# Two-layer block: pooled and gated-recurrent mixing, convolution, feed-forward and normalisation

A Trainium2 kernel in raw Bass for eight cores, and a series of changes to it. Each change is traced through the code, then its result is given.

The kernel processes 2048 prompt tokens in two halves of 1024, with 16 sample tokens appended to the second half. Python generators act as threads that yield `Op` objects, and `Sched` places these into one instruction stream per engine when the kernel is built. `WAIT` events and the `TAKE` and `GRAB` pools decide the order in which operations are emitted and which slot, bank or page each one uses, but they add no semaphore wait. The semaphore waits come from the `Buf` objects that each `Op` lists as reads and writes. Most weights pass through a six-slot `ring`, scratch data through 27 pages of `arena`, and matmul results through eight PSUM banks, while `hT` and `mixT` hold the normalised and mixed activations.

## The inputs

The reference program's inputs, by name, type and shape, before any split over the cores:

~~~text
x_prompt: float32 [8, 2048, 1024]
x_sample: float32 [128, 1, 1024]
state_pool: float32 [1, 128, 15, 256]
state_hgrn: float32 [1, 128, 6, 128, 128]
state_conv: float32 [1, 128, 2, 1024]
norm_mix: float32 [2, 1024]
norm_mlp: float32 [2, 1024]
norm_final: float32 [1024]
even_w_in: float32 [1, 1024, 3328]
pool_w: float32 [1, 4, 64, 64]
pool_scale: float32 [1, 256]
hgrn_lb_logits: float32 [3, 768]
hgrn_gain: float32 [1, 768]
even_w_out: float32 [1, 1024, 1024]
odd_w_in: float32 [1, 1024, 3072]
conv_w: float32 [1, 3, 1024]
odd_w_out: float32 [1, 1024, 1024]
ff_w1: float32 [2, 1024, 4096]
ff_w2: float32 [2, 4096, 1024]
~~~

## The kernel

This version passes the check below. Parts that the changes do not touch are left out, as marked.

~~~python
import numpy as np
import ml_dtypes
from contextlib import ExitStack
from collections import deque
import concourse.bass as bass
import concourse.mybir as mybir
from concourse.bass_utils import run_bass_kernel_spmd
F32 = mybir.dt.float32
BF16 = mybir.dt.bfloat16
AF = mybir.ActivationFunctionType
ALU = mybir.AluOpType
AX = mybir.AxisListType
NT = 2048
NSMP = 16
NTOK = NT + NSMP
EPS = 1e-6
NSLOT = 6
NPAGE = 27
SPLIT = 1024
NXC = NTOK - SPLIT
PGW = 528
SAME_ENGINE_SYNC = True
EMBED_WAITS = True
U_HEAD = 0
U_POOL = 6
U_WO = 7
U_FF0 = 9
U_CONV = 25
U_OO = 33
U_FF1 = 35
NU = 51
class Buf:
    __slots__ = ("name", "w", "r", "wt", "rt")
    def __init__(self, name):
        self.name = name
        self.w = None
        self.r = {}
        self.wt = 0.0
        self.rt = 0.0
class DSem:
    def __init__(self, h):
        self.h = h
        self.count = 0
class Prog:
    ENG = ("sp", "act", "dve", "pool", "pe")
    def __init__(self):
        self.streams = {e: [] for e in self.ENG}
        self.seq = {e: 0 for e in self.ENG}
        self.waited = {e: {} for e in self.ENG}
        self.esem = {}
        self.dsems = []
# ... lines 52 to 64 left out
        def add(tok):
            if tok is None:
                return
            if tok[0] == "e":
                if tok[1] == eng and (eng == "pe" or not SAME_ENGINE_SYNC):
                    return
                k = ("e", tok[1])
            else:
                k = ("d", id(tok[1]))
            if self.waited[eng].get(k, 0) >= tok[2]:
                return
            if k not in need or need[k][2] < tok[2]:
                need[k] = tok
# ... lines 78 to 122 left out
class Op:
    __slots__ = ("eng", "fn", "reads", "writes", "multi", "dsem", "occ", "dur", "lat", "tab", "nbytes")
    def __init__(self, eng, fn, reads, writes, multi=False, dsem=None, occ=0.1, dur=0.1, lat=0.12, tab=None, nbytes=0):
        self.eng = eng
        self.fn = fn
        self.reads = Prog._flat(reads)
        self.writes = Prog._flat(writes)
        self.multi = multi
        self.dsem = dsem
        self.occ = occ
        self.dur = dur
        self.lat = lat
        self.tab = tab
        self.nbytes = nbytes
class Thread:
    __slots__ = ("gen", "prio", "name", "pend", "block", "done", "jit")
    def __init__(self, gen, prio, name):
        self.gen = gen
        self.prio = prio
        self.name = name
        self.pend = None
        self.block = None
        self.done = False
class Pool:
    def __init__(self, items):
        self.items = deque(items)
    def put(self, *xs):
        for x in xs:
            self.items.append(x)
class Pages:
    def __init__(self, n, bufs, main):
        self.used = [False] * n
        self.bufs = bufs
        self.main = main
        self.retired = False
# ... lines 158 to 178 left out
        return got
    def put(self, start, k=1):
        for i in range(start, start + k):
            assert self.used[i]
            self.used[i] = False
class Sched:
    PRIO_W = 0.006
    TAB = 1.3
    TABW = 0.6
    JIT = 0
    PRI = {'norma': 0, 'frontA': 6.4, 'add': 9.3, 'pools': 10.8, 'normy': 40.2, 'cchain': 38.2, 'normc': 0, 'normz': 0.9, 'poolA': 0, 'ff': 32.0, 'normb': 4.3, 'relu': 0, 'dense': 29.8, 'normd': 4.6, 'backB': 0, 'normp': 7.6, 'poolB': 2.8}
    SEED = 652144
    DMA_RATE = {"sp": 265e3, "act": 200e3, "pool": 280e3}
    def __init__(self, prog):
        self.prog = prog
        self.free = {e: 0.0 for e in Prog.ENG}
        self.tab = None
        self.dma_free = 0.0
        self.threads = []
        self.ev = set()
        self.rng = self.SEED
    def spawn(self, gen, prio, name=""):
        prio = self.PRI.get(name.rstrip("0123456789_"), prio)
        th = Thread(gen, prio, name)
        self.threads.append(th)
        self.step(th, None)
# ... lines 205 to 300 left out
def build():
    nc = bass.Bass("TRN2", target_bir_lowering=False)
    def din(name, shape, dt=F32):
        return nc.dram_tensor(name, shape, dt, kind="ExternalInput").ap()
    def dout(name, shape, dt=F32):
        return nc.dram_tensor(name, shape, dt, kind="ExternalOutput").ap()
# ... lines 307 to 324 left out
    P = Prog()
    S = Sched(P)
    EV = S.ev
    with ExitStack() as es:
        E = es.enter_context
        def sb(name, shape, dt=F32):
            return E(nc.sbuf_tensor(name, shape, dt))
# ... lines 332 to 346 left out
        pst = [E(nc.psum_tensor(f"pp{i}", [128, 512], F32)) for i in range(8)]
# ... lines 348 to 360 left out
        for e in Prog.ENG:
            P.esem[e] = E(nc.semaphore(f"es_{e}"))
        def new_dsem(name):
            d = DSem(E(nc.semaphore(name)))
# ... lines 365 to 372 left out
        misc_ptr = [0]
        def misc():
            d = misc_ds[misc_ptr[0] % len(misc_ds)]
            misc_ptr[0] += 1
            return d
        block = E(nc.Block())
        HT = [[(0, 384), (384, 768)], [(768, 1280), (1280, 1664), (1664, 2048)]]
        DT = [[(0, 384), (384, 768)], [(768, 1200), (1200, 1632), (1632, 2064)]]
        if SPLIT == 1024:
            HT = [[(0, 512), (512, 1024)], [(1024, 1536), (1536, 2048)]]
            DT = [[(0, 512), (512, 1024)], [(1024, 1376), (1376, 1728), (1728, 2064)]]
        HTALL = HT[0] + HT[1]
        TCUT = 1952
        ORG = [0, SPLIT]
        NOV = 8 if SPLIT + PGW <= NXC else 0
        cuts = sorted({sum(HT[0][0]) // 2} | {v for part in HT + DT for ab in part for v in ab} | {NT, NTOK, 432 if SPLIT == 768 else 512})
        TB = cuts
        XB = sorted({sum(HT[0][0]) // 2} | {v - ORG[hf] for hf in range(2) for ab in DT[hf] for v in ab} | {SPLIT, NT - SPLIT, NXC, TCUT - SPLIT})
# ... lines 391 to 393 left out
        def segs(bounds, a, b):
            return [i for i in range(len(bounds) - 1) if bounds[i] < b and bounds[i + 1] > a]
        def bx(c, a, b):
            return [Bx_[c][i] for i in segs(XB, a, b)] + (B_pg[NPAGE + c] if b > SPLIT and NOV else [])
        def bh(c, a, b):
            return [Bh_[c][i] for i in segs(TB, a, b)]
        def bhall(a, b):
            return [x for c in range(8) for x in bh(c, a, b)]
        def bm(c, a, b):
            return [Bm_[c][i] for i in segs(TB, a, b)]
# ... lines 404 to 415 left out
        B_V = [Buf(f"V{i}") for i in range(6)]
# ... lines 417 to 425 left out
        TABS = {AF.Exp: "e", AF.Ln: "e", AF.Sigmoid: "s"}
        def ACT(out, in_, func, R, W, scale=1.0, bias=0.0, accum=None):
            def f(e):
                if accum is None:
                    return e.activation(out=out, in_=in_, func=func, bias=bias, scale=scale)
                return e.activation(out=out, in_=in_, func=func, bias=bias, scale=scale, accum_out=accum)
            d = 0.19 + ncols(out) / 1200.0
            if not isinstance(scale, float):
                d += 0.093
            if not isinstance(bias, float):
                d += 0.093
            if accum is not None:
                d += 0.19
            return Op("act", f, R, W, multi=accum is not None, occ=d - 0.07, dur=d, tab=TABS.get(func))
        def dcost(n, rate, over=0.16):
            return over + n / 960.0 / rate
        def TT(out, in0, in1, op, R, W, eng="dve"):
            fast = out.dtype == BF16 and in0.dtype == BF16 and in1.dtype == BF16 and not (isps(in0) or isps(in1))
            d = dcost(ncols(out), 2 if fast else 1)
            if eng == "pool":
                d = 0.35 + ncols(out) / 520.0
                W = list(W) + [B_poolser]
            return Op(eng, lambda e: e.tensor_tensor(out=out, in0=in0, in1=in1, op=op), R, W, occ=d, dur=d)
        def TS(out, in0, s1, op0, R, W, s2=None, op1=None, eng="dve"):
# ... lines 450 to 454 left out
            if eng == "pool":
                d = 0.35 + ncols(out) / 520.0
                W = list(W) + [B_poolser]
            return Op(eng, f, R, W, occ=d, dur=d)
        def STT(out, in0, scalar, in1, op0, op1, R, W):
            d = dcost(ncols(out), 1, 0.21)
            return Op("dve", lambda e: e.scalar_tensor_tensor(out=out, in0=in0, scalar=scalar, in1=in1,
                                                              op0=op0, op1=op1), R, W, occ=d, dur=d)
# ... lines 463 to 468 left out
        def SCAN(out, d0, d1, initial, R, W):
            d = 0.2 + ncols(out) / 480.0
            return Op("dve", lambda e: e.tensor_tensor_scan(out=out, data0=d0, data1=d1, initial=initial,
                                                            op0=ALU.add, op1=ALU.add), R, W, occ=d, dur=d)
        def MMG(mms, R, W, passes=1):
            def f(e):
                ins = None
                for (o, l, r, s, t) in mms:
                    ins = e.matmul(o, l, r, start=s, stop=t)
                return ins
            d = passes * sum(max(ncols(o) / 2400.0 + 0.0035, 0.03) for (o, l, r, s, t) in mms) + 0.01
            return Op("pe", f, R, W, multi=True, occ=d, dur=d, lat=0.22)
        def TRG(trs, R, W):
# ... lines 482 to 487 left out
            return Op("pe", f, R, W, multi=True, occ=d, dur=d, lat=0.22)
        def DMA(q, dsem, pairs, R, W, nbytes, **kw):
            fns = [(lambda e, o=o, i=i: e.dma_start(out=o, in_=i, **kw)) for (o, i) in pairs]
            return Op(q, fns, R, W, dsem=dsem, occ=0.55 * len(pairs), nbytes=nbytes)
        def pgf(p, n=512, o=0):
            if p >= NPAGE:
                return x_sb[:, p - NPAGE, SPLIT + o:SPLIT + o + n]
            return arena[:, p * PGW + o:p * PGW + o + n]
        def pgh(p, hi):
            return pgf(p, 256, 256 * hi).bitcast(BF16)
        def pgb(p, n=1):
            return [B_pg[i] for i in range(p, p + n)]
        PS = Pool(range(8))
        HB0 = 8
        POOLPOS = 3
        XGATE = 0
        HB1 = 4
        RING = Pool(range(NSLOT))
        PAGES = Pages(NPAGE + NOV, B_pg, NPAGE)
        bank = lambda k: pst[k][:, :]
        bank_bf = lambda k: pst[k][:, :].bitcast(BF16)
        def WAIT(*keys):
            return ("wait", keys)
        def TAKE(pool, n=1):
            return ("take", pool, n)
        def GRAB(*sizes):
            return ("grab", PAGES, list(sizes))
        loaded = {}
        gate_x1 = []
        unit_cols = {u: 4096 for u in range(NU)}
        unit_cols[U_POOL] = 2048
        for c in range(8):
            unit_cols[U_CONV + c] = 3072
        Q_HEAD = Pool(range(NSLOT))
        Q_HEAD1 = Pool(range(3))
        Q_DENSE = Pool(range(4))
        def g_load(seq, quota, gates={}):
            for key, u in seq:
                after_ = ()
                if key == ("P", 0) or key[:3] == ("W", 0, 0):
                    tl, nr = (mixT, 2) if key[0] == "P" else (hT, 4)
                    r0 = 0 if key[0] == "P" else 4 * key[3]
                    yield DMA("pool", new_dsem(f"ds_side{len(loaded)}{key[0]}"),
                              [(tl[:, r0 + i:r0 + i + 2, SPLIT:NT], wst[u, :, i * 1024:(i + 2) * 1024].rearrange("p (r n) -> p r n", r=2))
                               for i in range(0, nr, 2)], (),
                              [x for r in range(r0, r0 + nr) for x in (bm if nr == 2 else bh)(r, SPLIT, NT)], nbytes=nr * 1024 * 512)
                    loaded[key] = -1
                    EV.add(("ld", key))
                    continue
                yield TAKE(quota)
                (s,) = yield TAKE(RING)
                pairs = []
                st = 1024 if key == ("H", 0, 0) else 2048
                for c0 in range(0, unit_cols[u], st):
                    c1 = min(c0 + st, unit_cols[u])
                    pairs.append((ring[:, s, c0:c1], wst[u, :, c0:c1]))
                if key[0] == "H":
                    for i, pr in enumerate(pairs):
                        k = st // 1024
                        if key in gates:
                            g_ = gates[key][min(i * k // 2, len(gates[key]) - 1)]
                            yield WAIT(g_[0])
                            after_ = g_[1]
                        if key == ("H", 0, 5):
                            gate_x1.extend(B_ring[s])
                        yield DMA("pool", ring_ds[s][i * k], [pr], after_, B_ring[s][i * k:(i + 1) * k], nbytes=st * 512)
                else:
                    yield DMA("pool", ring_ds[s][0], pairs, after_, B_ring[s], nbytes=unit_cols[u] * 512)
                loaded[key] = s
                EV.add(("ld", key))
        def release(key, quota):
            s = loaded.pop(key)
            if s < 0:
                return
            RING.put(s)
            quota.put(0)
# ... lines 564 to 590 left out
        OML, NOML = 6, 12
        def g_norm(n, a, b, xap, xbf, final=False, seng="dve"):
            N = b - a
# ... lines 594 to 635 left out
        def g_norm_tail(n, a, b, xap, xbf, seng):
            N = b - a
            e = min(b, NT) - a
            NXG = 3
# ... lines 640 to 643 left out
            BO = [Buf(f"yo{c}") for c in range(8)]
            yield MEMSET(yo[:, 0, 0:1], 0.0, pgb(pO, -(-8 * N // PGW)) + BO)
            for c in range(8):
# ... lines 647 to 653 left out
                if c == 5:
                    (pk,) = yield TAKE(PS)
                if c >= 5:
                    yield MMG([(bank(pk)[:, 0:N], onesf, acc if c == 5 else s_, c == 5, c == 7)], (BA_ if c == 5 else Bs_) + [B_const], [B_ps[pk]], passes=4)
            lt, Bl, rs, Br = pgf(pS[0], N), pgb(pS[0]), pgf(pR, N), pgb(pR)
            yield ACT(lt, bank(pk)[:, 0:N], AF.Ln, [B_ps[pk]], Bl, scale=1.0 / 1024, bias=EPS)
            PS.put(pk)
            yield ACT(rs, lt, AF.Exp, Bl, Br, scale=-0.5)
            if b > NT:
                s3 = pgf(pS[1], 128).rearrange("p (c t) -> p c t", t=16)
                xs3 = x_sb[:, :, NT - SPLIT:NXC]
                yield TT(s3, xs3, rs[:, e:N].unsqueeze(1).broadcast_to([128, 8, 16]), ALU.mult, [x for c in range(8) for x in xbf(c)] + Br, pgb(pS[1]))
                yield TT(s3, s3, gfin.unsqueeze(2).broadcast_to([128, 8, 16]), ALU.mult, pgb(pS[1]) + [B_const], pgb(pS[1]))
                yield DMA("sp", misc(), [(ys, s3)], pgb(pS[1]), (), nbytes=65536)
            for i in range(4):
                for c, eng in ((1 + i, "pool"), ((0, 4, 5, 6)[i], "dve")):
                    if eng == "pool" and i < NXG:
                        yield TT(yo[:, c, 0:e], pgf(pX[i], e), rs[:, 0:e], ALU.mult, pgb(pX[i]) + Br, [BO[c]], eng="pool")
                    elif eng == "dve":
                        yield STT(yo[:, c, 0:e], xap(c)[:, 0:e], gfin[:, c:c + 1], rs[:, 0:e], ALU.mult, ALU.mult, xbf(c) + Br + [B_const], [BO[c]])
            yield STT(yo[:, 7, 0:e], xap(7)[:, 0:e], gfin[:, 7:8], rs[:, 0:e], ALU.mult, ALU.mult, xbf(7) + Br + [B_const], [BO[7]])
            for i, cs in enumerate(((0, 1), (4, 5), (2, 3), (6, 7))):
                yield DMA(("sp", "act")[i % 2 if b > NT else 0], y_ds[y_ptr[0] % len(y_ds)],
                          [(yp[:, cs[0]:cs[1] + 1, a:a + e], yo[:, cs[0]:cs[1] + 1, 0:e])], [BO[c] for c in cs], (), nbytes=e * 1024)
                y_ptr[0] += 1
        def xloc(half, a, b):
            o = ORG[half]
            return (lambda c: x_sb[:, c, a - o:b - o]), (lambda c: bx(c, a - o, b - o))
        def g_x0():
            for t, (a, b) in enumerate(HT[0]):
                m = (a + b) // 2
                for i, (u, v) in enumerate([(a, m), (m, b)] if t == 0 else [(a, b)]):
                    nq = 2 if t == 0 else 4
                    if t == 1:
                        yield WAIT(("ld", ("H", 0, 1)), ("hT", 0, 0))
                    for q in range(nq):
                        cs = slice(8 // nq * q, 8 // nq * (q + 1))
                        src = xp0[:, i, cs, :] if t == 0 else xp[:, cs, u:v]
                        yield DMA("sp", x_ds[x_ptr[0]], [(x_sb[:, cs, u:v], src)], [B_ring[loaded[("H", 0, 1)]]] if t == 1 and q == 0 else (),
                                  [x for c in range(cs.start, cs.stop) for x in bx(c, u, v)], nbytes=4096 // nq * (v - u))
                        x_ptr[0] += 1
                        for c in range(cs.start, cs.stop):
                            EV.add(("x", 0, u, c))
                        EV.add(("xl", u, q))
                    if t == 0:
                        S.spawn(g_normx(u, v), 0, f"normp{u}")
                    else:
                        S.spawn(g_norm(0, u, v, *xloc(0, u, v)), 5, f"normx{u}")
        def g_normx(a, b):
            N = b - a
            if a > 0:
                yield WAIT(("hT", 0, 0))
            xap, xbf = xloc(0, a, b)
            pA, pS, pT = yield GRAB(1, 1, 1)
            acc = [(pgf(pA, N, 256 * i), [B_pg[pA][i]]) for i in range(2)]
            sq = [(pgf(p, N, 256 * i), [B_pg[p][i]]) for p in (pS, pT) for i in range(2)]
            (pk,) = yield TAKE(PS)
            for q in range(2):
                A, BA = acc[q]
                for i in range(4):
                    c = 4 * q + i
                    if i == 1:
                        yield TT(A, xap(c), xap(c), ALU.mult, xbf(c), BA)
                    else:
                        s_, Bs_ = sq[i]
                        yield ACT(s_, xap(c), AF.Square, xbf(c), Bs_)
                        if i == 2:
                            yield TT(A, A, sq[0][0], ALU.add, BA + sq[0][1], BA)
                        if i >= 2:
                            yield TT(A, A, s_, ALU.add, BA + Bs_, BA)
                yield MMG([(bank(pk)[:, 0:N], onesf, A, q == 0, q == 1)], BA + [B_const], [B_ps[pk]], passes=4)
            (lt, Bl), (rs, Br) = sq[0], sq[1]
            yield ACT(lt, bank(pk)[:, 0:N], AF.Ln, [B_ps[pk]], Bl, scale=1.0 / 1024, bias=EPS)
            PS.put(pk)
            yield ACT(rs, lt, AF.Exp, Bl, Br, scale=-0.5)
            for c in range(8):
                yield STT(hT[:, c, a:b], xap(c), gcols[:, c:c + 1], rs, ALU.mult, ALU.mult, xbf(c) + Br + [B_const], bh(c, a, b))
                if c == 0:
                    EV.add(("hT", 0, a, "s"))
            EV.add(("hT", 0, a))
            for p in (pA, pS, pT):
                PAGES.put(p)
        x_ptr = [0]
        def g_x1():
            yield WAIT(("front", 5, 1), ("poolp", 0))
            prev = None
            for (a, b) in HT[1]:
                if prev is not None:
                    yield WAIT(("hT", 0, prev))
                prev = a
                ap = mixT[:, :, SPLIT:NT].bitcast(F32)[:, :, 0:b - a]
                for q in range(4):
                    yield DMA("sp", stg_ds[q], [(ap[:, 2 * q:2 * q + 2, :], xp[:, 2 * q:2 * q + 2, a:b])], gate_x1,
                              bm(2 * q, SPLIT, NT) + bm(2 * q + 1, SPLIT, NT), nbytes=1024 * (b - a))
                    EV.add(("x", 0, a, 2 * q))
                    EV.add(("x", 0, a, 2 * q + 1))
                yield WAIT(("op_done", 0, 0))
                S.spawn(g_norm(0, a, b, lambda c, ap=ap: ap[:, c, :], lambda c: bm(c, SPLIT, NT), seng="pool"), 60, f"normy{a}")
            S.spawn(g_norm0_s(), 61, "norm0_s")
        def g_norm0_s():
            pX, pS = yield GRAB(1, 1)
            xv, BX = pgf(pX, 128), pgb(pX)
            sv, BS = pgf(pS, 128), pgb(pS)
            st = pgf(pS, 384)
            ssum, lt, rs = st[:, 128:144], st[:, 144:160], st[:, 160:176]
            yield DMA("sp", misc(), [(xv, xs)], (), BX, nbytes=65536)
            yield TT(sv, xv, xv, ALU.mult, BX, BS)
            yield Op("dve", lambda e: e.tensor_reduce(out=ssum, in_=sv.rearrange("p (c t) -> p t c", t=16), axis=AX.X, op=ALU.add),
                     BS, BS, occ=0.3, dur=0.3)
            (pk,) = yield TAKE(PS)
            yield MMG([(bank(pk)[:, 0:16], onesf, ssum, True, True)], BS + [B_const], [B_ps[pk]], passes=4)
            yield ACT(lt, bank(pk)[:, 0:16], AF.Ln, [B_ps[pk]], BS, scale=1.0 / 1024, bias=EPS)
            PS.put(pk)
            yield ACT(rs, lt, AF.Exp, BS, BS, scale=-0.5)
            x3 = xv.rearrange("p (c t) -> p c t", t=16)
            s3 = sv.rearrange("p (c t) -> p c t", t=16)
            yield TT(s3, x3, rs.unsqueeze(1).broadcast_to([128, 8, 16]), ALU.mult, BX + BS, BS)
            yield TT(hT[:, :, NT:NTOK], s3, gcols[:, 0:8].unsqueeze(2).broadcast_to([128, 8, 16]), ALU.mult,
                     BS + [B_const], bhall(NT, NTOK))
            PAGES.put(pX)
            PAGES.put(pS)
            EV.add(("hT", 0, NT))
# ... lines 776 to 778 left out
        NPREM = -(-8 * (SPLIT - XS0 - XS1) // PGW)
# ... lines 780 to 808 left out
        Q_HB = Pool(range(HB0))
        def htake(half, n=1):
            yield TAKE(Q_HB, n)
            got = yield TAKE(PS, n)
            return got
        def hput(k):
            PS.put(k)
            Q_HB.put(0)
# ... lines 817 to 819 left out
        def g_front(h, t):
            half = int(t >= len(HT[0]))
            T0, T1 = HTALL[t]
            L = T1 - T0
# ... lines 824 to 832 left out
            tk = slice(T0, T1)
            def Wr(r, kc):
                return ring[:, sl, r * 1024 + kc * 128:r * 1024 + kc * 128 + 128]
            def proj(k, r, a, b, W):
                return MMG([(bank(k)[:, a - T0:b - T0], Wr(r, kc), hT[:, kc, a:b], kc == 0, kc == 7) for kc in range(8)],
                           [B_ring[sl][r]] + bhall(a, b), W)
            def proji(k, a, b, W):
                return MMG([(bank(k)[:, j - T0:j - T0 + 128], hT[:, kc, j:j + 128], Wr(1, kc), kc == 0, kc == 7)
                            for j in range(a, b, 128) for kc in range(8)], [B_ring[sl][1]] + bhall(a, b), W)
            first = (h, t) == (0, 0)
            if first:
                Tm = mids[1]
                kf, ki, kg = yield from htake(half, 3)
                Bx2 = {k: [Buf(f"fh{k}_{i}") for i in range(2)] for k in (kf, ki, kg)}
                yield WAIT(("hT", 0, T0, "s"))
                for kc in range(8):
                    yield MMG([(bank(kf)[:, 0:Tm - T0], Wr(0, kc), hT[:, kc, T0:Tm], kc == 0, kc == 7)],
                              [B_ring[sl][0]] + bh(kc, T0, Tm), [B_ps[kf], Bx2[kf][0]])
                yield proji(ki, T0, Tm, [B_ps[ki], Bx2[ki][0]])
                yield proj(kg, 2, T0, Tm, [B_ps[kg], Bx2[kg][0]])
                yield WAIT(("hT", 0, Tm))
                yield proj(kf, 0, Tm, T1, [B_ps[kf], Bx2[kf][1]])
            else:
                (kf,) = yield from htake(half)
                if (h, t) == (0, 0):
                    for kc in range(8):
                        yield MMG([(bank(kf)[:, 0:L], Wr(0, kc), hT[:, kc, T0:T1], kc == 0, kc == 7)],
                                  [B_ring[sl][0]] + bh(kc, T0, T1), [B_ps[kf]])
                else:
                    yield proj(kf, 0, T0, T1, [B_ps[kf]])
            yield ACT(s1, bank(kf)[:, 0:L], AF.Sigmoid, [B_ps[kf]], Bs1, scale=-1.0)
            hput(kf)
            if first:
                yield proji(ki, Tm, T1, [B_ps[ki], Bx2[ki][1]])
            else:
                (ki,) = yield from htake(half)
                yield proji(ki, T0, T1, [B_ps[ki]])
            yield ACT(sgi, bank(ki)[:, 0:L], AF.Sigmoid, [B_ps[ki]], Bsgi)
            yield TT(vtok, bank(ki)[:, 0:L], sgi, ALU.mult, [B_ps[ki]] + Bsgi, Bv)
            hput(ki)
            PAGES.put(p3)
            if first:
                yield proj(kg, 2, Tm, T1, [B_ps[kg], Bx2[kg][1]])
            else:
                (kg,) = yield from htake(half)
                yield proj(kg, 2, T0, T1, [B_ps[kg]])
            yield ACT(sg, bank(kg)[:, 0:L], AF.Sigmoid, [B_ps[kg]], Bsg)
            hput(kg)
            gst[(h, t)] = (p1, p2)
            EV.add(("front", h, t))
        def g_back(h, t):
            half = int(t >= len(HT[0]))
            T0, T1 = HTALL[t]
            L = T1 - T0
# ... lines 887 to 903 left out
            G = Gx[:, 1:L + 1]
# ... lines 905 to 914 left out
            M = gsm[:, h, 0:nj + 1]
# ... lines 916 to 942 left out
            PAGES.put(p1)
            yield ACT(cc, ce, AF.Exp, Bce, Bcc)
            (kp, ks) = yield from htake(half, 2)
            yield TRG([(bank_bf(kp)[:, j * 128:(j + 1) * 128], kd[:, j * 128:(j + 1) * 128], identb) for j in range(nj)],
                      Bkd + [B_cbig], [B_ps[kp]])
            yield MMG([(bank(ks)[:, j * 128:(j + 1) * 128], kd[:, j * 128:(j + 1) * 128], qd[:, j * 128:(j + 1) * 128], True, True)
                       for j in range(nj)], Bq + Bkd, [B_ps[ks]])
            yield ACT(kt, bank_bf(kp)[:, 0:L], AF.Copy, [B_ps[kp]], Bkt)
            hput(kp)
            yield TT(sm.rearrange("p (j t) -> p j t", t=128), bank(ks)[:, 0:L].rearrange("p (j t) -> p j t", t=128),
                     maskT.unsqueeze(1).broadcast_to([128, nj, 128]), ALU.mult, [B_ps[ks], B_cbig], Bsm)
            hput(ks)
            if t > 0:
                yield WAIT(("V", h, t - 1))
            (kd_, ko) = yield from htake(half, 2)
            yield MMG([(bank(kd_)[:, j * 128:(j + 1) * 128], kt[:, j * 128:(j + 1) * 128], vtok[:, j * 128:(j + 1) * 128], True, True)
                       for j in range(nj)], Bv + Bkt, [B_ps[kd_]])
            cc3 = cc.unsqueeze(2).broadcast_to([128, nj, 128])
            Spb3 = Spb.rearrange("p (j v) -> p j v", v=128)
            yield TT(Spb3[:, 0:1, :], Vc[:, h:h + 1, :], cc3[:, 0:1, :], ALU.mult, [B_V[h]] + Bcc + Blf[0][1:], BSpj[0], eng="pool")
            Vin, BVin = Vc[:, h, :], [B_V[h]]
            for j in range(nj):
                Vout, BVout = (V3[:, j, :], BVj[j]) if j < nj - 1 else (Vc[:, h, :], [B_V[h]])
                yield STT(Vout, Vin, cc[:, j:j + 1], bank(kd_)[:, j * 128:(j + 1) * 128], ALU.mult, ALU.add,
                          BVin + Bcc + [B_ps[kd_]] + BG, BVout)
                Vin, BVin = Vout, BVout
                if j == nj - 2:
                    yield TT(Spb3[:, 1:nj, :], V3[:, 0:nj - 1, :], cc3[:, 1:nj, :], ALU.mult, BVj + BG + Bcc, BSpj[1:], eng="pool")
            for j in range(nj):
                yield MMG([(bank(ko)[:, j * 128:(j + 1) * 128], Spb[:, j * 128:(j + 1) * 128], qd[:, j * 128:(j + 1) * 128], True, False),
                           (bank(ko)[:, j * 128:(j + 1) * 128], vtok[:, j * 128:(j + 1) * 128], sm[:, j * 128:(j + 1) * 128], False, True)],
                          BSpj[j] + Bv + Bq + Bsm, [B_ps[ko]])
            hput(kd_)
            PAGES.put(pg[1])
            PAGES.put(pg[4])
            PAGES.put(pg[5])
            EV.add(("V", h, t))
            yield ACT(osq, bank(ko)[:, 0:L], AF.Square, [B_ps[ko]], Bosq)
            (km,) = yield from htake(half)
            yield MMG([(bank(km)[:, 0:L], onesb, osq, True, True)], Bosq + [B_cbig], [B_ps[km]])
            yield ACT(rstd, bank(km)[:, 0:L], AF.Ln, [B_ps[km]], Brstd, bias=EPS)
            hput(km)
            yield ACT(rstd, rstd, AF.Exp, Brstd, Brstd, scale=-0.5)
            yield TT(t1, bank(ko)[:, 0:L], rstd, ALU.mult, [B_ps[ko]] + Brstd, Bt1)
            hput(ko)
            if T0 >= SPLIT:
                yield WAIT(("hT", 0, HT[1][-1][0]))
            yield STT(mixT[:, 2 + h, tk], t1, gaincol[:, h:h + 1], sg, ALU.mult, ALU.mult,
                      Bt1 + Bsg + [B_const], bm(2 + h, T0, T1))
            EV.add(("mix", 2 + h, t))
            PAGES.put(p2)
# ... lines 994 to 1006 left out
        def g_head_sample(h, sl):
# ... lines 1008 to 1013 left out
            PB = pgb(pg[0], 4)
# ... lines 1015 to 1046 left out
            BPV = pgb(pg[1])
# ... lines 1048 to 1061 left out
            BPS = pgb(pg[2])
# ... lines 1063 to 1071 left out
            (km,) = yield TAKE(PS)
            yield MMG([(bank(km)[:, 0:16], onesb, osq_s, True, True)], Bs + [B_cbig], [B_ps[km]])
            yield ACT(rs_s, bank(km)[:, 0:16], AF.Ln, [B_ps[km]], Bs, bias=EPS)
            PS.put(km)
            yield ACT(rs_s, rs_s, AF.Exp, Bs, Bs, scale=-0.5)
            yield TT(t1_s, oT, rs_s, ALU.mult, [B_ps[ko]] + Bs, Bs)
            PS.put(ko)
            yield STT(mixT[:, 2 + h, NT:NTOK], t1_s, gaincol[:, h:h + 1], sgT, ALU.mult, ALU.mult,
                      Bs + [B_const], bm(2 + h, NT, NTOK))
            EV.add(("mix", 2 + h, "s"))
            PAGES.put(pg[0], 4)
            for p in pg[1:]:
                PAGES.put(p)
        Q_BACK = Pool(range(4))
        Q_FRONT = Pool(range(4))
        def g_fronts():
            for t in range(len(HT[0])):
                for h in range(6):
                    (q,) = yield TAKE(Q_FRONT)
                    S.spawn(g_frontq(h, t, q, 0), 6, f"frontA{h}_{t}")
            for half in range(1, 2):
                for hp in range(3):
                    for t, h in [(t, 2 * hp + i) for t in range(half * len(HT[0]), len(HT[half]) + half * len(HT[0])) for i in range(2)]:
                        (q,) = yield TAKE(Q_FRONT)
                        S.spawn(g_frontq(h, t, q, half), 6 if half == 0 else 14, f"front{"AB"[half]}{h}_{t}")
        def g_frontq(h, t, q, half):
            yield from g_front(h, t)
            S.spawn(g_backq(h, t, q), 4 + h + 6 * t if half == 0 else 14, f"back{"AB"[half]}{h}_{t}")
        def g_backq(h, t, q):
            yield from g_back(h, t)
            Q_FRONT.put(q)
            ndone[0] += 1
            if ndone[0] == 6 * len(HTALL):
                EV.add("heads_done")
                Q_DENSE.put(0, 0)
        ndone = [0]
        def g_pool(half, c, sl):
            pgs = yield GRAB(1, 1, 1, 1, 1, 1) if c == 1 else GRAB(1, 1, 1, 1, 1)
            ue, A_, B_ = (pgf(pgs[i], 528) for i in range(3))
            Bu, BA, BB = (pgb(pgs[i]) for i in range(3))
            dbf, Bd = pgh(pgs[3], 0), pgb(pgs[3])
            fx, Bfx = pgf(pgs[4])[:, 0:16], pgb(pgs[4])
            if c == 1:
                C_, BC = pgf(pgs[5], 528), pgb(pgs[5])
            else:
                C_, BC = B_, BB
            for (a, b) in HT[half]:
                tk = slice(a, b)
                L = b - a
                yield WAIT(*[("hT", 0, m) for m in ([a, (a + b) // 2] if a == 0 else [a])])
                (ku,) = yield TAKE(PS)
                def wp(kc):
                    j = kc * 256 + c * 128
                    if sl < 0:
# ... lines 1126 to 1212 left out
        NPAIR = 4
        def htiles(a, b):
            out = [t for t in range(len(HTALL)) if HTALL[t][0] < b and HTALL[t][1] > a]
            return out + (["s"] if b > NT else [])
        def g_add(half, c, a, b, pk, ev, src=None):
            o = ORG[half]
            if src is None:
# ... lines 1220 to 1232 left out
        def g_outproj(half, layer, n):
            kA, kB = ("W", half, layer, 0), ("W", half, layer, 1)
            yield WAIT(("ld", kA), ("ld", kB))
            sl = (loaded[kA], loaded[kB])
            for (a, b) in DT[half]:
                if layer == 0 and half == 1:
                    yield WAIT("retired")
                if layer == 0:
                    yield WAIT(*[("mix", c, t) for c in range(8) for t in htiles(a, b)])
                else:
                    yield WAIT(*[("cmix", c, a) for c in range(8)])
                S.spawn(g_norm(n, a, b, *xloc(half, a, b)), 3, f"norm{"zabcd"[n]}{a}")
                for c in range(8):
                    src = None
                    if layer == 0 and half == 1:
                        yield WAIT(("xr", c), *[("yo", ta, c) for (ta, tb) in DT[0] if ta < b - SPLIT and tb > a - SPLIT])
                        lim = 2 * SPLIT
                        if b > lim:
                            yield WAIT("xr2")
                        if a < lim:
                            src = []
                            for (u, v, ap, bf) in ((0, XS0, xstage(c)[:, 0:XS0], bh(c, SPLIT, DT[1][1][1])),
                                                   (XS0, XS0 + XS1, xstage(c)[:, XS0:XS0 + XS1], bh(c, SPLIT + 2 * XS0, NTOK)),
                                                   (XS0 + XS1, SPLIT, xst["prem"][:, c, :], pgb(xst["p"], NPREM)),
                                                   (SPLIT, NXC, x_sb[:, c, SPLIT:NXC], [])):
                                lo, hi = max(u + SPLIT, a), min(v + SPLIT, b)
                                if lo < hi:
                                    src.append((lo, hi, ap[:, lo - SPLIT - u:hi - SPLIT - u], bf))
                    (pk,) = yield TAKE(PS)
                    m = c % 4
                    def wo(kc):
                        j = kc * 512 + m * 128
                        if sl[0] < 0:
                            return hT[:, 4 * (c // 4) + j // 1024, SPLIT + j % 1024:SPLIT + j % 1024 + 128]
                        return ring[:, sl[c // 4], j:j + 128]
                    BW = [x for r in range(4) for x in bh(4 * (c // 4) + r, SPLIT, NT)] if sl[0] < 0 else [B_ring[sl[c // 4]]]
                    yield MMG([(bank(pk)[:, 0:b - a], wo(kc), mixT[:, kc, a:b], kc == 0, kc == 7) for kc in range(8)],
                              [x for kc in range(8) for x in bm(kc, a, b)] + BW, [B_ps[pk]])
                    EV.add(("op0", half))
                    S.spawn(g_add(half, c, a, b, pk, ("x", n, a, c), src), 1, "add")
            release(kA, Q_DENSE)
            release(kB, Q_DENSE)
            if (half, layer) == (0, 0):
                HID[0].put(2, 3)
            EV.add(("op_done", half, layer))
        HID = [Pool(range(2)), Pool(range(8))]
# ... lines 1279 to 1295 left out
        def g_ff1(half, layer):
            n_in = 1 if layer == 0 else 3
            for p in range(NPAIR):
                ss = (2 * p, 2 * p + 1)
                for (a, b) in DT[half]:
                    N = b - a
                    for s in ss:
                        key = ("F1", half, layer, s)
                        yield WAIT(("hT", n_in, a), ("ld", key))
                        sl = loaded[key]
                        (k,) = yield TAKE(HID[half])
                        hid_of[(half, layer, s, a)] = k
                        for n in range(4):
                            (pk,) = yield TAKE(PS)
                            yield MMG([(bank(pk)[:, 0:N], ring[:, sl, kc * 512 + n * 128:kc * 512 + (n + 1) * 128],
                                        hT[:, kc, a:b], kc == 0, kc == 7) for kc in range(8)],
                                      [B_ring[sl]] + bhall(a, b), [B_ps[pk]])
                            S.spawn(g_relu(half, layer, s, a, n, k, N, pk), 1, "relu")
                for s in ss:
                    release(("F1", half, layer, s), Q_DENSE)
        def g_ff2(half, layer, n_after):
            for p in range(NPAIR):
# ... lines 1318 to 1325 left out
                for (ta, a, b) in tiles:
                    N = b - a
# ... lines 1328 to 1351 left out
        def g_conv_chain(half, c):
# ... lines 1353 to 1361 left out
            for (a, b) in DT[half]:
                N = b - a
# ... lines 1364 to 1402 left out
        def g_conv(half):
# ... lines 1404 to 1410 left out
            for (c, (a, b)) in seq:
                    key = ("C", half, c)
                    yield WAIT(("ld", key), ("hT", 2, a))
                    sl = loaded[key]
                    if a == DT[half][0][0]:
                        S.spawn(g_conv_chain(half, c), 2, f"cchain{c}")
                    for i_, off in enumerate((128, 256, 0)):
                        (pk,) = yield TAKE(PS)
                        yield MMG([(bank(pk)[:, 0:b - a], ring[:, sl, k8 * 384 + off:k8 * 384 + off + 128], hT[:, k8, a:b], k8 == 0, k8 == 7)
                                   for k8 in range(8)], [B_ring[sl]] + bhall(a, b), [B_ps[pk]])
                        cbank[(c, a, i_)] = pk
                        EV.add(("cmm", c, a, i_))
                    if (a, b) == DT[half][-1]:
                        release(key, Q_DENSE)
        def g_dense(half):
            if half == 0:
                S.spawn(g_outproj(0, 0, 1), 19, "op")
            else:
                yield from g_outproj(1, 0, 1)
            S.spawn(g_ff1(half, 0), 22, "ff1")
            yield from g_ff2(half, 0, 2)
            yield from g_conv(half)
            yield from g_outproj(half, 1, 3)
            S.spawn(g_ff1(half, 1), 22, "ff1")
            yield from g_ff2(half, 1, 4)
            EV.add(("dense", half))
        def g_denses():
            yield from g_dense(0)
            yield from g_dense(1)
        def dense_seq(half):
            out = [(("W", half, 0, i), U_WO + i) for i in range(2)] if half else []
            for s in range(8):
                out.append((("F1", half, 0, s), U_FF0 + 2 * s))
                if s % 2:
                    out += [(("F2", half, 0, s - 1 + i), U_FF0 + 2 * (s - 1 + i) + 1) for i in range(2)]
            out += [(("C", half, c), U_CONV + c) for c in range(8)]
            out += [(("W", half, 1, i), U_OO + i) for i in range(2)]
            for s in range(8):
                out.append((("F1", half, 1, s), U_FF1 + 2 * s))
                if s % 2:
                    out += [(("F2", half, 1, s - 1 + i), U_FF1 + 2 * (s - 1 + i) + 1) for i in range(2)]
            return out
        def head_seq(half):
            hs = [(("H", half, h), U_HEAD + h) for h in range(6)]
            hs.insert(POOLPOS if half == 0 else 6, (("P", half), U_POOL))
            if half == 0:
                hs += [(("W", 0, 0, i), U_WO + i) for i in range(2)]
            return hs
        def g_dense_load():
            yield WAIT(("ld", ("H", 0, 5)))
            yield from g_load(dense_seq(0) + dense_seq(1), Q_DENSE)
        S.spawn(g_load(head_seq(0), Q_HEAD, {
            ("H", 0, 0): [(("xl", 0, 1), bx(7, 0, 256)), (("xl", 256, 1), bx(7, 256, 512))], ("H", 0, 2): [(("xl", 512, 3), bx(7, 512, 1024))]}), 40, "hload")
        def g_hload1():
            yield WAIT(("ld", ("F1", 0, 0, 0)))
            yield from g_load(head_seq(1), Q_HEAD1)
        S.spawn(g_hload1(), 43, "hload1")
        S.spawn(g_x0(), 41, "x0")
        S.spawn(g_const(), 0, "const")
        S.spawn(g_dense_load(), 42, "dload")
        S.spawn(g_fronts(), 6, "fronts")
        S.spawn(g_hbq(), 0, "hbq")
        S.spawn(g_pools(0), 7, "pools0")
        S.spawn(g_x1(), 50, "x1")
        S.spawn(g_x1r(), 30, "x1r")
        S.spawn(g_denses(), 20, "dense")
        def g_pools1():
            yield WAIT(("op0", 0))
# ... lines 1479 to 1482 left out
        def make_body(name, final=False):
            def body(eng):
                for waits, fn, inc in P.streams[name]:
                    embed = None
                    if EMBED_WAITS and inc is True and waits:
                        embed = waits[-1]
                        waits = waits[:-1]
# ... lines 1490 to 1506 left out
KC_COLS = 524
# ... lines 1508 to 1535 left out
_NC_CACHE = {}
def kernel(x_prompt, x_sample, state_pool, state_hgrn, state_conv, norm_mix, norm_mlp, norm_final,
# ... lines 1538 to 1589 left out
    R = res.results
    S = lambda a: np.ascontiguousarray(a, dtype=np.float32)
# ... lines 1592 to 1604 left out
~~~

## The check

Each version is built for the chip and then run in the instruction-level simulator with its race detector on. The run must end, and the outputs must be finite and agree with the reference within bounds. A version can fail by a data race (a PSUM bank conflict among them), a semaphore race, a deadlock, NaN or inf, wrong values, a read of memory that it has not written, or a refusal by the build. The simulator fills memory that was never written with NaN and refuses most reads of bytes that still belong to an earlier tile.

## Change 1, to the kernel above

~~~diff
--- before.py
+++ after.py
@@ -182,12 +182,12 @@
             assert self.used[i]
             self.used[i] = False
 class Sched:
-    PRIO_W = 0.006
+    PRIO_W = 0.003
     TAB = 1.3
     TABW = 0.6
-    JIT = 0
-    PRI = {'norma': 0, 'frontA': 6.4, 'add': 9.3, 'pools': 10.8, 'normy': 40.2, 'cchain': 38.2, 'normc': 0, 'normz': 0.9, 'poolA': 0, 'ff': 32.0, 'normb': 4.3, 'relu': 0, 'dense': 29.8, 'normd': 4.6, 'backB': 0, 'normp': 7.6, 'poolB': 2.8}
-    SEED = 652144
+    JIT = 0.0
+    PRI = {'norma': 0, 'frontA': 6.4, 'add': 0, 'pools': 10.8, 'normy': 52.5, 'cchain': 25.7, 'normc': 0, 'normz': 4.2, 'poolA': 3.1, 'ff': 37.1, 'normb': 4.2, 'relu': 0}
+    SEED = 718428
     DMA_RATE = {"sp": 265e3, "act": 200e3, "pool": 280e3}
     def __init__(self, prog):
         self.prog = prog
@@ -501,7 +501,7 @@
         HB0 = 8
         POOLPOS = 3
         XGATE = 0
-        HB1 = 4
+        HB1 = 3
         RING = Pool(range(NSLOT))
         PAGES = Pages(NPAGE + NOV, B_pg, NPAGE)
         bank = lambda k: pst[k][:, :]
@@ -668,14 +668,16 @@
             for i in range(4):
                 for c, eng in ((1 + i, "pool"), ((0, 4, 5, 6)[i], "dve")):
                     if eng == "pool" and i < NXG:
-                        yield TT(yo[:, c, 0:e], pgf(pX[i], e), rs[:, 0:e], ALU.mult, pgb(pX[i]) + Br, [BO[c]], eng="pool")
+                        yield TT(yo[:, c, :], pgf(pX[i], N), rs, ALU.mult, pgb(pX[i]) + Br, [BO[c]], eng="pool")
                     elif eng == "dve":
-                        yield STT(yo[:, c, 0:e], xap(c)[:, 0:e], gfin[:, c:c + 1], rs[:, 0:e], ALU.mult, ALU.mult, xbf(c) + Br + [B_const], [BO[c]])
-            yield STT(yo[:, 7, 0:e], xap(7)[:, 0:e], gfin[:, 7:8], rs[:, 0:e], ALU.mult, ALU.mult, xbf(7) + Br + [B_const], [BO[7]])
+                        yield STT(yo[:, c, :], xap(c), gfin[:, c:c + 1], rs, ALU.mult, ALU.mult, xbf(c) + Br + [B_const], [BO[c]])
+            yield STT(yo[:, 7, :], xap(7), gfin[:, 7:8], rs, ALU.mult, ALU.mult, xbf(7) + Br + [B_const], [BO[7]])
             for i, cs in enumerate(((0, 1), (4, 5), (2, 3), (6, 7))):
                 yield DMA(("sp", "act")[i % 2 if b > NT else 0], y_ds[y_ptr[0] % len(y_ds)],
                           [(yp[:, cs[0]:cs[1] + 1, a:a + e], yo[:, cs[0]:cs[1] + 1, 0:e])], [BO[c] for c in cs], (), nbytes=e * 1024)
                 y_ptr[0] += 1
+            if b > NT:
+                yield DMA("sp", misc(), [(ys, yo[:, :, e:N])], BO, (), nbytes=65536)
         def xloc(half, a, b):
             o = ORG[half]
             return (lambda c: x_sb[:, c, a - o:b - o]), (lambda c: bx(c, a - o, b - o))
@@ -684,12 +686,10 @@
                 m = (a + b) // 2
                 for i, (u, v) in enumerate([(a, m), (m, b)] if t == 0 else [(a, b)]):
                     nq = 2 if t == 0 else 4
-                    if t == 1:
-                        yield WAIT(("ld", ("H", 0, 1)), ("hT", 0, 0))
                     for q in range(nq):
                         cs = slice(8 // nq * q, 8 // nq * (q + 1))
                         src = xp0[:, i, cs, :] if t == 0 else xp[:, cs, u:v]
-                        yield DMA("sp", x_ds[x_ptr[0]], [(x_sb[:, cs, u:v], src)], [B_ring[loaded[("H", 0, 1)]]] if t == 1 and q == 0 else (),
+                        yield DMA("sp", x_ds[x_ptr[0]], [(x_sb[:, cs, u:v], src)], (),
                                   [x for c in range(cs.start, cs.stop) for x in bx(c, u, v)], nbytes=4096 // nq * (v - u))
                         x_ptr[0] += 1
                         for c in range(cs.start, cs.stop):
@@ -1460,7 +1460,7 @@
             yield WAIT(("ld", ("H", 0, 5)))
             yield from g_load(dense_seq(0) + dense_seq(1), Q_DENSE)
         S.spawn(g_load(head_seq(0), Q_HEAD, {
-            ("H", 0, 0): [(("xl", 0, 1), bx(7, 0, 256)), (("xl", 256, 1), bx(7, 256, 512))], ("H", 0, 2): [(("xl", 512, 3), bx(7, 512, 1024))]}), 40, "hload")
+            ("H", 0, 0): [(("xl", 0, 1), bx(7, 0, 256)), (("xl", 256, 1), bx(7, 256, 512))], ("H", 0, 1): [(("xl", 512, 3), bx(7, 512, 1024))]}), 40, "hload")
         def g_hload1():
             yield WAIT(("ld", ("F1", 0, 0, 0)))
             yield from g_load(head_seq(1), Q_HEAD1)
~~~

The change retunes scheduler constants and `HB1`, lets `yo` carry the sample columns to `ys`, drops the wait before the second load in `g_x0`, and moves a load gate to `("H", 0, 1)`. Two things are to be checked: whether the `pX` pages hold written values in columns `e:N` when the pool `TT` reads them, and whether the gated `("H", 0, 1)` load can always proceed.

The tail tile that ends at 2064 has `b > NT`, so its columns `e:N` are the 16 sample tokens. The pool `TT` covers channels 1 to 3 and lists `pgb(pX[i])`, which puts it behind the page's recorded writers. At the gate, `("H", 0, 1)` waits on `("xl", 512, 3)`, set after the fourth load of columns 512 to 1024. `g_x0` no longer waits before that load, so the gate opens. Neither place decides.

The deciding buffer is `ys`. The tail keeps its DMA from `s3` and gains `yield DMA("sp", misc(), [(ys, yo[:, :, e:N])], BO, (), nbytes=65536)`. Each writes all 65536 bytes, and each has the write list `()`, so no `Buf` stands for `ys`. The products that write `BO` read `pX`, `Br`, x and `gfin`; none waits for the first DMA.

Both use the SP queue, yet the Trainium skill's page "DMA: Bandwidth & Descriptors" states that one queue does not order two DMAs; only a wait on the first one's completion semaphore does. None is recorded, so the two writes race. In the `STT` channels both copies agree up to rounding, so a chip would take no harm there.

Verdict: it fails with a data race.

Result: the version failed with a data race.

~~~text
RaceCondition: Single-core race (core 0)
WRITE(ys) without proper synchronization with prior op WRITE(ys) that updates ds_misc13 to 32, but this WRITE only waited on ds_misc13 >= 16. Both are SDMA packets (numbered per (queue, engine) ring, over the whole run, in the order their producers registered them): prior is packets on HWDGE queue of SP (qSPDynamicHW) engines 0,1,2,3,4,5,6,7,8,9,10,11,12,13,14,15 (#85 on engine 0); current is packets on HWDGE queue of SP (qSPDynamicHW) engines 0,1,2,3,4,5,6,7,8,9,10,11,12,13,14,15 (#88 on engine 0): same ring (engine 0), but no packet from #85 up to (not including) #88 carries DMB or WB, and a [cut]
[cut]
~~~

## Change 2, to the kernel above

~~~diff
--- before.py
+++ after.py
@@ -963,15 +963,13 @@
             Vin, BVin = Vc[:, h, :], [B_V[h]]
             for j in range(nj):
                 Vout, BVout = (V3[:, j, :], BVj[j]) if j < nj - 1 else (Vc[:, h, :], [B_V[h]])
+                yield ACT(Spb[:, j * 128:(j + 1) * 128], Vin, AF.Copy, BVin + BG + Bcc + Blf[0][1:], BSpj[j], scale=cc[:, j:j + 1])
                 yield STT(Vout, Vin, cc[:, j:j + 1], bank(kd_)[:, j * 128:(j + 1) * 128], ALU.mult, ALU.add,
                           BVin + Bcc + [B_ps[kd_]] + BG, BVout)
-                Vin, BVin = Vout, BVout
-                if j == nj - 2:
-                    yield TT(Spb3[:, 1:nj, :], V3[:, 0:nj - 1, :], cc3[:, 1:nj, :], ALU.mult, BVj + BG + Bcc, BSpj[1:], eng="pool")
-            for j in range(nj):
                 yield MMG([(bank(ko)[:, j * 128:(j + 1) * 128], Spb[:, j * 128:(j + 1) * 128], qd[:, j * 128:(j + 1) * 128], True, False),
                            (bank(ko)[:, j * 128:(j + 1) * 128], vtok[:, j * 128:(j + 1) * 128], sm[:, j * 128:(j + 1) * 128], False, True)],
                           BSpj[j] + Bv + Bq + Bsm, [B_ps[ko]])
+                Vin, BVin = Vout, BVout
             hput(kd_)
             PAGES.put(pg[1])
             PAGES.put(pg[4])
@@ -1085,18 +1083,14 @@
         Q_BACK = Pool(range(4))
         Q_FRONT = Pool(range(4))
         def g_fronts():
-            for t in range(len(HT[0])):
-                for h in range(6):
-                    (q,) = yield TAKE(Q_FRONT)
-                    S.spawn(g_frontq(h, t, q, 0), 6, f"frontA{h}_{t}")
-            for half in range(1, 2):
+            for half in range(2):
                 for hp in range(3):
                     for t, h in [(t, 2 * hp + i) for t in range(half * len(HT[0]), len(HT[half]) + half * len(HT[0])) for i in range(2)]:
                         (q,) = yield TAKE(Q_FRONT)
                         S.spawn(g_frontq(h, t, q, half), 6 if half == 0 else 14, f"front{"AB"[half]}{h}_{t}")
         def g_frontq(h, t, q, half):
             yield from g_front(h, t)
-            S.spawn(g_backq(h, t, q), 4 + h + 6 * t if half == 0 else 14, f"back{"AB"[half]}{h}_{t}")
+            S.spawn(g_backq(h, t, q), 4 + 2 * h if half == 0 else 14, f"back{"AB"[half]}{h}_{t}")
         def g_backq(h, t, q):
             yield from g_back(h, t)
             Q_FRONT.put(q)
~~~

The change computes each block of `Spb` with a scaled `ACT` copy inside the `j` loop, beside its matmuls, and issues the first half's fronts by head pair. Two things are to be checked: whether `BSpj[j]`, `BVin` and `Blf` order each `ACT` against every other access to those bytes, and whether the new front order lets every `TAKE` and `WAIT` be met.

Block `j` of `Spb` is written by an `ACT` under `BSpj[j]` and read by the matmuls of that `j`, which list it; block 0 is also written before that by the kept pool `TT`, under `BSpj[0]`. The `ACT` reads `Vin` under `BVin`, and carries `BG`, `Bcc` and `Blf[0][1:]`, which the kernel's two pool products, one kept and one removed, named between them. `Vin, BVin = Vout, BVout` closes each trip, so block `j` reads the state after block `j - 1`. The last `STT` writes `Vc` under `B_V[h]`, which the first `ACT` read, so it waits. Bank `ko` gets one closed start/stop pair per trip. The Trainium skill's page "PSUM — Partial Sum Buffer" says a starting matmul clears bits, not data, so finished columns survive.

The fronts now run, as head and tile, (0,0), (1,0), (0,1), (1,1), then the next pairs. `g_back` waits on `("V", h, t - 1)`, whose front took its `Q_FRONT` slot earlier, so no slot holder waits for a later front. Six head units fit six ring slots without a release, because `("P", 0)` and the first `W` units bypass `RING`. The last first-half front is (5,1), on which `g_x1` waits. Every `TAKE` and `WAIT` is met.

Verdict: it passes the check.

Result: the version passed the check.

## Change 3, to the kernel above

This one passes the check and is taken as given; a later change starts from it.

~~~diff
--- before.py
+++ after.py
@@ -182,12 +182,12 @@
             assert self.used[i]
             self.used[i] = False
 class Sched:
-    PRIO_W = 0.006
+    PRIO_W = 0.003
     TAB = 1.3
     TABW = 0.6
-    JIT = 0
-    PRI = {'norma': 0, 'frontA': 6.4, 'add': 9.3, 'pools': 10.8, 'normy': 40.2, 'cchain': 38.2, 'normc': 0, 'normz': 0.9, 'poolA': 0, 'ff': 32.0, 'normb': 4.3, 'relu': 0, 'dense': 29.8, 'normd': 4.6, 'backB': 0, 'normp': 7.6, 'poolB': 2.8}
-    SEED = 652144
+    JIT = 0.0
+    PRI = {'norma': 0, 'frontA': 6.4, 'add': 0, 'pools': 10.8, 'normy': 52.5, 'cchain': 25.7, 'normc': 0, 'normz': 4.2, 'poolA': 3.1, 'ff': 37.1, 'normb': 4.2, 'relu': 0}
+    SEED = 718428
     DMA_RATE = {"sp": 265e3, "act": 200e3, "pool": 280e3}
     def __init__(self, prog):
         self.prog = prog
@@ -501,7 +501,7 @@
         HB0 = 8
         POOLPOS = 3
         XGATE = 0
-        HB1 = 4
+        HB1 = 3
         RING = Pool(range(NSLOT))
         PAGES = Pages(NPAGE + NOV, B_pg, NPAGE)
         bank = lambda k: pst[k][:, :]
@@ -685,11 +685,11 @@
                 for i, (u, v) in enumerate([(a, m), (m, b)] if t == 0 else [(a, b)]):
                     nq = 2 if t == 0 else 4
                     if t == 1:
-                        yield WAIT(("ld", ("H", 0, 1)), ("hT", 0, 0))
+                        yield WAIT(("ld", ("H", 0, 2)), ("hT", 0, 256))
                     for q in range(nq):
                         cs = slice(8 // nq * q, 8 // nq * (q + 1))
                         src = xp0[:, i, cs, :] if t == 0 else xp[:, cs, u:v]
-                        yield DMA("sp", x_ds[x_ptr[0]], [(x_sb[:, cs, u:v], src)], [B_ring[loaded[("H", 0, 1)]]] if t == 1 and q == 0 else (),
+                        yield DMA("sp", x_ds[x_ptr[0]], [(x_sb[:, cs, u:v], src)], B_ring[loaded[("H", 0, XGATE)]] if t == 1 and q == 0 else (),
                                   [x for c in range(cs.start, cs.stop) for x in bx(c, u, v)], nbytes=4096 // nq * (v - u))
                         x_ptr[0] += 1
                         for c in range(cs.start, cs.stop):
@@ -704,7 +704,7 @@
             if a > 0:
                 yield WAIT(("hT", 0, 0))
             xap, xbf = xloc(0, a, b)
-            pA, pS, pT = yield GRAB(1, 1, 1)
+            pA, pS, pT, pU, pV = yield GRAB(1, 1, 1, 1, 1)
             acc = [(pgf(pA, N, 256 * i), [B_pg[pA][i]]) for i in range(2)]
             sq = [(pgf(p, N, 256 * i), [B_pg[p][i]]) for p in (pS, pT) for i in range(2)]
             (pk,) = yield TAKE(PS)
@@ -722,16 +722,22 @@
                         if i >= 2:
                             yield TT(A, A, s_, ALU.add, BA + Bs_, BA)
                 yield MMG([(bank(pk)[:, 0:N], onesf, A, q == 0, q == 1)], BA + [B_const], [B_ps[pk]], passes=4)
+            xg = [(pgf(p, N, 256 * i), [B_pg[p][i]]) for p in (pU, pV) for i in range(2)]
+            nx = 0
+            for c in range(nx):
+                yield ACT(xg[c][0], xap(7 - c), AF.Copy, xbf(7 - c) + [B_const], xg[c][1], scale=gcols[:, 7 - c:8 - c])
             (lt, Bl), (rs, Br) = sq[0], sq[1]
             yield ACT(lt, bank(pk)[:, 0:N], AF.Ln, [B_ps[pk]], Bl, scale=1.0 / 1024, bias=EPS)
             PS.put(pk)
             yield ACT(rs, lt, AF.Exp, Bl, Br, scale=-0.5)
-            for c in range(8):
+            for c in range(8 - nx):
                 yield STT(hT[:, c, a:b], xap(c), gcols[:, c:c + 1], rs, ALU.mult, ALU.mult, xbf(c) + Br + [B_const], bh(c, a, b))
                 if c == 0:
                     EV.add(("hT", 0, a, "s"))
+                if c < nx:
+                    yield TT(hT[:, 7 - c, a:b], xg[c][0], rs, ALU.mult, xg[c][1] + Br, bh(7 - c, a, b), eng="pool")
             EV.add(("hT", 0, a))
-            for p in (pA, pS, pT):
+            for p in (pA, pS, pT, pU, pV):
                 PAGES.put(p)
         x_ptr = [0]
         def g_x1():
@@ -1460,7 +1466,7 @@
             yield WAIT(("ld", ("H", 0, 5)))
             yield from g_load(dense_seq(0) + dense_seq(1), Q_DENSE)
         S.spawn(g_load(head_seq(0), Q_HEAD, {
-            ("H", 0, 0): [(("xl", 0, 1), bx(7, 0, 256)), (("xl", 256, 1), bx(7, 256, 512))], ("H", 0, 2): [(("xl", 512, 3), bx(7, 512, 1024))]}), 40, "hload")
+            ("H", 0, 0): [(("xl", 0, 1), bx(7, 0, 256)), (("xl", 256, 1), bx(7, 256, 512))]}), 40, "hload")
         def g_hload1():
             yield WAIT(("ld", ("F1", 0, 0, 0)))
             yield from g_load(head_seq(1), Q_HEAD1)
~~~

## Change 4, to the kernel above

~~~diff
--- before.py
+++ after.py
@@ -182,12 +182,12 @@
             assert self.used[i]
             self.used[i] = False
 class Sched:
-    PRIO_W = 0.006
+    PRIO_W = 0.003
     TAB = 1.3
     TABW = 0.6
-    JIT = 0
-    PRI = {'norma': 0, 'frontA': 6.4, 'add': 9.3, 'pools': 10.8, 'normy': 40.2, 'cchain': 38.2, 'normc': 0, 'normz': 0.9, 'poolA': 0, 'ff': 32.0, 'normb': 4.3, 'relu': 0, 'dense': 29.8, 'normd': 4.6, 'backB': 0, 'normp': 7.6, 'poolB': 2.8}
-    SEED = 652144
+    JIT = 0.0
+    PRI = {'norma': 0, 'frontA': 6.4, 'add': 0, 'pools': 10.8, 'normy': 52.5, 'cchain': 25.7, 'normc': 0, 'normz': 4.2, 'poolA': 3.1, 'ff': 37.1, 'normb': 4.2, 'relu': 0}
+    SEED = 718428
     DMA_RATE = {"sp": 265e3, "act": 200e3, "pool": 280e3}
     def __init__(self, prog):
         self.prog = prog
@@ -501,7 +501,7 @@
         HB0 = 8
         POOLPOS = 3
         XGATE = 0
-        HB1 = 4
+        HB1 = 3
         RING = Pool(range(NSLOT))
         PAGES = Pages(NPAGE + NOV, B_pg, NPAGE)
         bank = lambda k: pst[k][:, :]
@@ -685,11 +685,11 @@
                 for i, (u, v) in enumerate([(a, m), (m, b)] if t == 0 else [(a, b)]):
                     nq = 2 if t == 0 else 4
                     if t == 1:
-                        yield WAIT(("ld", ("H", 0, 1)), ("hT", 0, 0))
+                        yield WAIT(("ld", ("H", 0, 0)), ("hT", 0, 0))
                     for q in range(nq):
                         cs = slice(8 // nq * q, 8 // nq * (q + 1))
                         src = xp0[:, i, cs, :] if t == 0 else xp[:, cs, u:v]
-                        yield DMA("sp", x_ds[x_ptr[0]], [(x_sb[:, cs, u:v], src)], [B_ring[loaded[("H", 0, 1)]]] if t == 1 and q == 0 else (),
+                        yield DMA("sp", x_ds[x_ptr[0]], [(x_sb[:, cs, u:v], src)], [B_ring[loaded[("H", 0, 0)]]] if t == 1 and q == 0 else (),
                                   [x for c in range(cs.start, cs.stop) for x in bx(c, u, v)], nbytes=4096 // nq * (v - u))
                         x_ptr[0] += 1
                         for c in range(cs.start, cs.stop):
@@ -1460,7 +1460,7 @@
             yield WAIT(("ld", ("H", 0, 5)))
             yield from g_load(dense_seq(0) + dense_seq(1), Q_DENSE)
         S.spawn(g_load(head_seq(0), Q_HEAD, {
-            ("H", 0, 0): [(("xl", 0, 1), bx(7, 0, 256)), (("xl", 256, 1), bx(7, 256, 512))], ("H", 0, 2): [(("xl", 512, 3), bx(7, 512, 1024))]}), 40, "hload")
+            ("H", 0, 0): [(("xl", 0, 1), bx(7, 0, 256)), (("xl", 256, 1), bx(7, 256, 512))], ("H", 0, 1): [(("xl", 512, 3), bx(7, 512, 1024))]}), 40, "hload")
         def g_hload1():
             yield WAIT(("ld", ("F1", 0, 0, 0)))
             yield from g_load(head_seq(1), Q_HEAD1)
~~~

The change retunes scheduler constants, lowers `HB1` to 3, makes the second load in `g_x0` wait on `("H", 0, 0)`, and moves the load gate to `("H", 0, 1)`. Two things are to be checked: whether the waits of `g_x0` and `g_load` form no cycle, and whether the smaller quota set by `HB1` still lets every `htake` be served.

The loads of columns 0 to 512 wait for nothing and set `("xl", 0, 1)` and `("xl", 256, 1)`, the gates of `("H", 0, 0)`. The second load waits on that unit and on `("hT", 0, 0)`, which `g_normx(0, 256)` sets using three pages, one bank and no ring slot. Its four DMAs then set `("xl", 512, 3)`, the gate of `("H", 0, 1)`. The `Buf` lists run the same way: the load lists the ring slot of `("H", 0, 0)`, and `("H", 0, 1)` lists `bx(7, 512, 1024)`. The chain only runs forward, so there is no cycle.

With three tokens in `Q_HB`, an ordinary front takes one bank and returns it before its next `htake`. `g_back` returns `kp` and `ks` before taking `kd_` and `ko`, and returns `kd_` before asking for `km`; no `WAIT` falls while it holds any of them. A pair needs two free tokens, so at most two backs sit on a `ko`, leaving one token. That token serves a `km` or a front's single bank, and comes back without a further take. The first front asks for three at once, which three tokens cover. Every `htake` in the printed lines is served.

Verdict: it passes the check.

Result: the version passed the check.

## Change 5, to the kernel above

~~~diff
--- before.py
+++ after.py
@@ -1423,10 +1423,7 @@
                     if (a, b) == DT[half][-1]:
                         release(key, Q_DENSE)
         def g_dense(half):
-            if half == 0:
-                S.spawn(g_outproj(0, 0, 1), 19, "op")
-            else:
-                yield from g_outproj(1, 0, 1)
+            yield from g_outproj(half, 0, 1)
             S.spawn(g_ff1(half, 0), 22, "ff1")
             yield from g_ff2(half, 0, 2)
             yield from g_conv(half)
@@ -1438,7 +1435,7 @@
             yield from g_dense(0)
             yield from g_dense(1)
         def dense_seq(half):
-            out = [(("W", half, 0, i), U_WO + i) for i in range(2)] if half else []
+            out = [(("W", half, 0, i), U_WO + i) for i in range(2)]
             for s in range(8):
                 out.append((("F1", half, 0, s), U_FF0 + 2 * s))
                 if s % 2:
@@ -1452,15 +1449,12 @@
             return out
         def head_seq(half):
             hs = [(("H", half, h), U_HEAD + h) for h in range(6)]
-            hs.insert(POOLPOS if half == 0 else 6, (("P", half), U_POOL))
-            if half == 0:
-                hs += [(("W", 0, 0, i), U_WO + i) for i in range(2)]
+            hs.insert(3 if half == 0 else 6, (("P", half), U_POOL))
             return hs
         def g_dense_load():
             yield WAIT(("ld", ("H", 0, 5)))
             yield from g_load(dense_seq(0) + dense_seq(1), Q_DENSE)
-        S.spawn(g_load(head_seq(0), Q_HEAD, {
-            ("H", 0, 0): [(("xl", 0, 1), bx(7, 0, 256)), (("xl", 256, 1), bx(7, 256, 512))], ("H", 0, 2): [(("xl", 512, 3), bx(7, 512, 1024))]}), 40, "hload")
+        S.spawn(g_load(head_seq(0), Q_HEAD), 40, "hload")
         def g_hload1():
             yield WAIT(("ld", ("F1", 0, 0, 0)))
             yield from g_load(head_seq(1), Q_HEAD1)
~~~

The change loads the first half's `W` units from `dense_seq`, removes the gates on the head loads, and runs the first `g_outproj` inline in `g_dense`. Two things are to be checked: whether the `W` weights occupy `hT[:, :, SPLIT:NT]` undisturbed until `g_outproj` has read them, and whether the inline `g_outproj` can finish without anything that `g_ff1` or `g_ff2` releases.

`dense_seq(0)` now starts with the two `W` units, and the test `key[:3] == ("W", 0, 0)` still sends each into four rows of `hT`, columns 1024 to 2048, under `bh(r, SPLIT, NT)`. `g_outproj` reads row `4 * (c // 4) + j // 1024`, where `j` is at most 7 × 512 + 3 × 128 = 3968, so the offset stays within 3, and `BW` lists the same buffers. The first half's norm tiles end at column 1024. The `normy` threads are spawned behind `yield WAIT(("op_done", 0, 0))`, set after the last matmul, and `g_norm0_s` writes only from `NT` on. The weights stay until they are read.

The inline `g_outproj` needs the `W` loads, the mix events of tiles 0 and 1, and banks. The `W` loads come first in their thread and take neither `Q_DENSE` nor `RING`, so six resident heads cannot hold them back. `("mix", 2 + h, t)` comes from `g_back`, and all twelve first-half fronts take `Q_FRONT` before any later one. `g_ff1` itself waits on `("hT", 1, a)`, downstream of `g_outproj`. The ungated `("H", 0, 1)` still meets the wait in `g_x0`.

Verdict: it passes the check.

Result: the version passed the check.

## Change 6, on top of change 3

~~~diff
--- before.py
+++ after.py
@@ -860,12 +860,7 @@
                 yield proj(kf, 0, Tm, T1, [B_ps[kf], Bx2[kf][1]])
             else:
                 (kf,) = yield from htake(half)
-                if (h, t) == (0, 0):
-                    for kc in range(8):
-                        yield MMG([(bank(kf)[:, 0:L], Wr(0, kc), hT[:, kc, T0:T1], kc == 0, kc == 7)],
-                                  [B_ring[sl][0]] + bh(kc, T0, T1), [B_ps[kf]])
-                else:
-                    yield proj(kf, 0, T0, T1, [B_ps[kf]])
+                yield proj(kf, 0, T0, T1, [B_ps[kf]])
             yield ACT(s1, bank(kf)[:, 0:L], AF.Sigmoid, [B_ps[kf]], Bs1, scale=-1.0)
             hput(kf)
             if first:
@@ -963,18 +958,12 @@
             (kd_, ko) = yield from htake(half, 2)
             yield MMG([(bank(kd_)[:, j * 128:(j + 1) * 128], kt[:, j * 128:(j + 1) * 128], vtok[:, j * 128:(j + 1) * 128], True, True)
                        for j in range(nj)], Bv + Bkt, [B_ps[kd_]])
-            cc3 = cc.unsqueeze(2).broadcast_to([128, nj, 128])
-            Spb3 = Spb.rearrange("p (j v) -> p j v", v=128)
-            yield TT(Spb3[:, 0:1, :], Vc[:, h:h + 1, :], cc3[:, 0:1, :], ALU.mult, [B_V[h]] + Bcc + Blf[0][1:], BSpj[0], eng="pool")
             Vin, BVin = Vc[:, h, :], [B_V[h]]
             for j in range(nj):
                 Vout, BVout = (V3[:, j, :], BVj[j]) if j < nj - 1 else (Vc[:, h, :], [B_V[h]])
+                yield ACT(Spb[:, j * 128:(j + 1) * 128], Vin, AF.Copy, BVin + BG + Bcc + Blf[0][1:], BSpj[j], scale=cc[:, j:j + 1])
                 yield STT(Vout, Vin, cc[:, j:j + 1], bank(kd_)[:, j * 128:(j + 1) * 128], ALU.mult, ALU.add,
                           BVin + Bcc + [B_ps[kd_]] + BG, BVout)
-                Vin, BVin = Vout, BVout
-                if j == nj - 2:
-                    yield TT(Spb3[:, 1:nj, :], V3[:, 0:nj - 1, :], cc3[:, 1:nj, :], ALU.mult, BVj + BG + Bcc, BSpj[1:], eng="pool")
-            for j in range(nj):
                 yield MMG([(bank(ko)[:, j * 128:(j + 1) * 128], Spb[:, j * 128:(j + 1) * 128], qd[:, j * 128:(j + 1) * 128], True, False),
                            (bank(ko)[:, j * 128:(j + 1) * 128], vtok[:, j * 128:(j + 1) * 128], sm[:, j * 128:(j + 1) * 128], False, True)],
                           BSpj[j] + Bv + Bq + Bsm, [B_ps[ko]])
~~~

The change removes a branch in `g_front` and, in `g_back`, replaces the pool products for `Spb` with a scaled `ACT` copy per `j`, each followed by its matmuls. Two things are to be checked: whether each `ACT` reads the `Vin` state meant for its block, before `Vc` is overwritten, and whether every earlier use of the bytes under `Spb` is ordered before `BSpj[j]` is written.

A tile has `L` = 512, and `sm` splits it into `nj` = 4 blocks of 128. `Vin` starts as `Vc[:, h, :]`. In the version it starts from, `Vin, BVin = Vout, BVout` advanced it on each trip; the diff deletes that line and puts nothing in its place. Trip 0 writes `V3[:, 0, :]`, but the `ACT` of trip 1 still reads `Vc`, so block 1 of `Spb` becomes `Vc` times `cc[:, 1:2]`. Blocks 2 and 3 repeat this, and no line of the loop reads `V3`. `Vc` is overwritten only by the last `STT`, so the order holds while the value is the wrong one.

For the bytes under `Spb`, each `ACT` lists `BG`, `Bcc` and `Blf[0][1:]` and writes `BSpj[j]`, which the matmuls of that `j` read. Those accesses are ordered. The branch removed from `g_front` sat in the `else` of `first`, which is the same test, so it never ran.

In every tile, 384 of 512 tokens multiply `qd` with a state that lacks the tile's preceding blocks. `ko` carries this through `t1` into `mixT` and the output projection, and the prompt output is wrong.

Verdict: it gives wrong values.

Result: the version gave wrong values.

~~~text
output 0 (8, 2048, 1024): relative error 1.462e-01 (under 2e-2 is asked for); farthest at (3, 1665, 242): -1.5988692045211792 for 1.597724437713623
output 1 (128, 1, 1024): relative error 5.883e-03 (under 2e-2 is asked for); farthest at (64, 0, 327): 1.1784353256225586 for 1.151472806930542
output 2 (1, 8, 15, 256): relative error 2.356e-03 (under 2e-2 is asked for); farthest at (0, 6, 3, 245): -0.16214899718761444 for -0.1733071506023407
output 3 (1, 8, 6, 128, 128): relative error 3.026e-03 (under 2e-2 is asked for); farthest at (0, 0, 0, 24, 18): 2.337254524230957 for 2.3234708309173584
output 4 (1, 8, 2, 1024): relative error 7.542e-03 (under 2e-2 is asked for); farthest at (0, 2, 0, 159): -0.6125484704971313 for -0.6633880138397217
[cut]
~~~
